# A change to a kernel

A Trainium2 kernel in raw Bass. Each change is traced through the code before it is run; then its result is given, and at the end why.

## The inputs

From the reference program:

~~~python
D_MODEL = 1024
BATCH = 1
SEQ = 256
DEPTH = 2
N_MEM = 256
HEAD_DIM = 64
MIX_WIDTH = D_MODEL
MEM_HEADS = 4
MEM_WIDTH = MEM_HEADS * HEAD_DIM
MAIN_WIDTH = MIX_WIDTH - MEM_WIDTH
SB_HEADS = MAIN_WIDTH // HEAD_DIM
CONV_WIDTH = 3
D_FF = -(-8 * D_MODEL // (3 * 256)) * 256
N_A_LAYERS = DEPTH // 2
N_B_LAYERS = DEPTH - N_A_LAYERS
BLOCK_Q = 128
EPS = 1e-6
CHUNK = 64
N_META = 16
Q_BLOCK = 128
N_MIXERS = 3
NEG_INF = -1e30
REL_BUCKETS = 32
REL_MAX_DIST = 128
REL_HEADS = 16
D_FF_2 = 2816
A_HEADS = 8
A_HD = 64
A_VD = 2 * A_HD
B_HEADS = 16
B_Q_RANK = 256
B_KV_RANK = 256
B_VD = 64
IDX_HEADS = 8
IDX_DIM = 64
TOPK_MAX = 256
C_Q_HEADS = 16
C_KV_HEADS = 2
C_GROUP = C_Q_HEADS // C_KV_HEADS
C_HD = 64
WINDOW = 128
WINDOW_CHUNKS = -(-WINDOW // CHUNK)
C_BEHIND = WINDOW_CHUNKS * CHUNK
_drawn_inputs = setup_inputs
def setup_inputs(seed=0):
    out = dict(first_inputs(seed))
    for name, value in second_inputs(seed + 1).items():
        if name != "x":
            out[name + "_2"] = value
    return out
def setup_inputs(seed=0):
    import zlib
    import numpy as np
    out = dict(_drawn_inputs(seed))
    spreads = {}
    factors = {'kv_norm': 2.742, 'mem_norm': 5.979, 'b_q_norm_2': 8.0}
    for name, (base, spread) in spreads.items():
        noise = np.random.default_rng([zlib.crc32(name.encode()), seed]).standard_normal(out[name].shape)
        drawn = base * np.exp(spread * noise) if base else spread * noise
        out[name] = __import__('jax').numpy.asarray(drawn.astype(out[name].dtype))
    for name, factor in factors.items():
        out[name] = (out[name] * factor).astype(out[name].dtype)
    return out
~~~

## The kernel

This version passes the check below. Parts that the changes do not touch are left out, as marked.

~~~python
from contextlib import ExitStack
import numpy as np
import concourse.bass as bass
from concourse import mybir
F32 = mybir.dt.float32
F32R = mybir.dt.float32r
ACT = mybir.ActivationFunctionType
ALU = mybir.AluOpType
AX = mybir.AxisListType
P = 128
D = 1024
KT = D // P
SEQ = 256
META = 16
TOK = META + SEQ
REAL = slice(META, TOK)
# ... lines 17 to 19 left out
HD = 64
# ... lines 21 to 24 left out
HEADS = 16
# ... lines 26 to 33 left out
LOG = KEYS_A + TOK + META
# ... lines 35 to 73 left out
def two_blocks(nc, A, out):
    st, chunks = plan()
    ctx = ExitStack()
    def sb(name, shape, dt=F32, where=ctx):
        return where.enter_context(nc.sbuf_tensor(name, shape, dt))
    def sem(name):
        return ctx.enter_context(nc.semaphore(name))
    with ctx:
        x = sb("x", [P, KT, TOK])
        xg_hi, xg_lo = sb("xg_hi", [P, KT, TOK], F32R), sb("xg_lo", [P, KT, TOK], F32R)
        with ExitStack() as ph:
            uv_hi = sb("uv_hi", [P, 2, HEADS, HD], F32R, ph)
            with ExitStack() as sub:
                uv = sb("uv", [P, 2, HEADS, HD], F32, sub)
# ... lines 88 to 93 left out
        ident, ones, halves, tri = (sb(n, [P, P]) for n in ("ident", "ones", "halves", "tri"))
        eps, gains, small = sb("eps", [P, 1]), sb("gains", [P, P + KT]), sb("small", [P, 4])
# ... lines 96 to 121 left out
                rbT, brow = sb("rbT", [HEADS, 32], F32, ph), sb("brow", [HEADS, SPAN], F32, ph)
        bias = sb("bias", [P, HEADS, LOG])
        with ExitStack() as ph:
            act2_hi, act2_lo = sb("act2_hi", [P, FT, TOK], F32R, ph), sb("act2_lo", [P, FT, TOK], F32R, ph)
            gate2, up2 = sb("gate2", [P, 2, TOK], F32, ph), sb("up2", [P, 2, TOK], F32, ph)
        with ExitStack() as ph:
            aqkv = sb("aqkv", [P, 2, 3, TOK], F32, ph)
            asq, avn = sb("asq", [P, 2, TOK], F32, ph), sb("avn", [P, 3, P], F32, ph)
            al, apd = sb("al", [P, 2, LOG], F32, ph), sb("apd", [P, LOG], F32, ph)
            anm, asm, ars = (sb(n, [P, 3, 2], F32, ph) for n in ("anm", "asm", "ars"))
            apt, apt0 = sb("apt", [P, 384], F32, ph), sb("apt0", [P, TOK], F32, ph)
            osq, oln, oy = (sb(n, [P, TOK], F32, ph) for n in ("osq", "oln", "oy"))
            asq_hi, asq_lo = (sb(n, [P, 2, TOK], F32R, ph) for n in ("asq_hi", "asq_lo"))
            halves_r = sb("halves_r", [P, P], F32R, ph)
        with ExitStack() as ph:
            kk = sb("kk", [P, 2, TOK], F32, ph)
            kk_hi, kk_lo = sb("kk_hi", [P, 2, TOK], F32R, ph), sb("kk_lo", [P, 2, TOK], F32R, ph)
            cq_hi, cq_lo = sb("cq_hi", [P, 2, SEQ], F32R, ph), sb("cq_lo", [P, 2, SEQ], F32R, ph)
            kid, wi, top = sb("kid", [P, TOK], F32, ph), sb("wi", [P, 2, 8], F32, ph), sb("top", [P, 2, 8], F32, ph)
            rel, score, vb = sb("rel", [P, 2, LOGB], F32, ph), sb("score", [P, LOGB], F32, ph), sb("vb", [P, 3, D], F32, ph)
            lq, rq = sb("lq", [P, 4], F32, ph), sb("rq", [P, 2, 4], F32, ph)
            bpt0, pair_rows = sb("bpt0", [P, SEQ], F32, ph), sb("pair_rows", [2 * META, 2], F32, ph)
            with ExitStack() as sub:
                ck, cks = (sb(n, [P, 2, TOK], F32, sub) for n in ("ck", "cks"))
                qi = sb("qi", [P, 4, SEQ], F32, sub)
                cq, cqs = (sb(n, [P, 2, SEQ], F32, sub) for n in ("cq", "cqs"))
                kd, kds, rck = (sb(n, [P, TOK], F32, sub) for n in ("kd", "kds", "rck"))
                rcq, rkd = sq[:, 0, :], sq[:, 1, :]
                wiT = sb("wiT", [8, SEQ], F32, sub)
                ckn = sb("ckn", [P, 2, TOK], F32, sub)
# ... lines 152 to 157 stand in the diff
        ot = bias[:, 0:5, :].rearrange("p h c -> p (h c)")[:, 0:2 * D].rearrange("p (t n) -> p t n", n=D)
        gated_sq, gated_ssq = gate1, up1[:, 0, :]
        meta_sq, meta_ssq = up1[:, 1, 0:KT * META], up1[:, 1, KT * META:KT * META + META]
        final_rstd, input_ssq = sq[:, 0, :], sq[:, 1, :]
        bank = ctx.enter_context(nc.psum_tensor("bank", [P, 8, 512], F32))
        scratch = nc.dram_tensor("bias_rows", [HEADS, SPAN], F32, kind="Internal").ap()
        skewed = nc.dram_tensor("bias_copies", [P, HEADS, SPAN], F32, kind="Internal").ap()
        landed = [sem(f"landed{s}") for s in range(2)]
        head_ready, rest_ready = sem("head_ready"), sem("rest_ready")
        half_head, half_rest = sem("half_head"), sem("half_rest")
        gate_landed = [sem(f"gate_landed{s}") for s in range(2)]
        gate_head, gate_rest, gate_used = sem("gate_head"), sem("gate_rest"), sem("gate_used")
        tile_head, tile_rest = sem("tile_head"), sem("tile_rest")
        stick_head, wo2_tile, diff_head = sem("stick_head"), sem("wo2_tile"), sem("diff_head")
        first_in = [[sem(f"first_in{c}{q}") for q in range(3)] for c in range(2)]
        second_head, second_rest = sem("second_head"), [sem(f"second_rest{c}") for c in range(2)]
        rows_summed, diag_ready = sem("rows_summed"), sem("diag_ready")
        x_copied, others_read = sem("x_copied"), sem("others_read")
        weights_used, drained = sem("weights_used"), sem("drained")
        parts, parts_read = sem("parts"), sem("parts_read")
        x_in, meta_in, vec_first, vec_in = (sem(n) for n in ("x_in", "meta_in", "vec_first", "vec_in"))
        mem_in = [sem(f"mem_in{half}") for half in range(2)]
        rb_in, rows_built, rows_stored, rows_copied = (sem(n) for n in ("rb_in", "rows_built", "rows_stored", "rows_copied"))
        uv_in, bias_cleared, bias_in, bias_ready = sem("uv_in"), sem("bias_cleared"), sem("bias_in"), sem("bias_ready")
        ident_ready, consts, causal_ready = sem("ident_ready"), sem("consts"), sem("causal_ready")
        vecs_turned, gains_ready, meta_turned = sem("vecs_turned"), sem("gains_ready"), sem("meta_turned")
        turned, meta_hi, input_ready = sem("turned"), sem("meta_hi"), sem("input_ready")
        lam_dots, lam_exp = sem("lam_dots"), sem("lam_exp")
        sq_ready, ssq_ready, xg_hi_ready, xg_ready = sem("sq_ready"), sem("ssq_ready"), sem("xg_hi_ready"), sem("xg_ready")
        stats_done, ln_done, rstd_ready = sem("stats_done"), sem("ln_done"), sem("rstd_ready")
# ... lines 188 to 199 left out
        i_cqs, i_cq_sum, i_rcq, i_cq, i_cq_hi, i_cq_ready = (sem(n) for n in ("i_cqs", "i_cq_sum", "i_rcq", "i_cq", "i_cq_hi", "i_cq_ready"))
# ... lines 201 to 206 left out
        b_sq, b_sums, b_rq, b_logits, b_max, b_exp = (sem(n) for n in ("b_sq", "b_sums", "b_rq", "b_logits", "b_max", "b_exp"))
# ... lines 208 to 249 left out
        class FeedForward:
            def __init__(self, n, cols, feeds, scale, hi, lo, gate, up, act_cols):
                self.n, self.cols, self.feeds, self.scale = n, cols, feeds, scale
# ... lines 253 to 293 left out
        def _(sp):
            def tiles(w, lo=0, hi=None):
                w = w if hi is None else w[:, lo:hi]
# ... lines 297 to 313 left out
            def mixer(stage, *columns):
                for c in range(stage.count):
                    if stage is not st["mem0"]:
# ... lines 317 to 369 left out
            def load_bias(i):
                for col, q0, rows in ((COL_A, META, P), (COL_B, META + P, P), (COL_M, 0, META)):
                    windows = bass.AP(skewed.tensor, TOK - 1 - q0, [[HEADS * SPAN - 1, rows], [SPAN, HEADS], [1, width(col)]])
                    sp.dma_start(bias[0:rows, bass.ds(2 * i, 2), col], windows[:, bass.ds(2 * i, 2), :]).then_inc(bias_in, 16)
# ... lines 374 to 417 left out
        def _(gp):
            steps = [0]
            def settle(ins):
                steps[0] += 1
                ins.then_inc(g_step, 1)
                gp.wait_ge(g_step, steps[0])
            def split(g, a, b):
                slot, t = g % 2, slice(a, b)
                gp.wait_ge(head_ready, g + 1)
                return gp.tensor_tensor(w_lo[slot][:, t], raw[slot][:, t], w_hi[slot][:, t].bitcast(F32), ALU.subtract)
            gp.memset(eps[:, :], EPS)
            gp.memset(ones[:, :], 1.0)
            gp.memset(halves[:, :], 0.0)
            gp.memset(vis[:, :], 0.0)
            settle(gp.memset(ident[:, :], 0.0))
            gp.affine_select(out=ident[:, :], in_=ident[:, :], compare_op=ALU.not_equal, fill=1.0, base=0,
                             pattern=[[-1, P]], channel_multiplier=1).then_inc(ident_ready, 1)
            settle(gp.affine_select(out=tri[:, :], in_=ones[:, :], compare_op=ALU.is_ge, fill=0.0, base=0,
                                    pattern=[[-1, P]], channel_multiplier=1))
            settle(gp.memset(halves[0:HD, 0:HD], 1.0))
            settle(gp.memset(halves[HD:P, HD:P], 1.0))
            settle(gp.memset(vis[0:HD, META + HD:KEYS_A], NEG))
            settle(gp.memset(vis[0:HD, KEYS_A + TOK - HD:LOGB], NEG))
# ... lines 441 to 453 left out
            def clear_ssq(e):
                gp.wait_ge(stats_done, e)
                settle(gp.memset(ssq[:, :], 0.0))
            def sum_squares(e, d, s):
# ... lines 458 to 461 left out
                gp.tensor_tensor(ssq[:, c], ssq[:, c], sq[:, s, c], ALU.add).then_inc(ssq_ready, 1)
            def sums(e, meanwhile=None):
# ... lines 464 to 477 left out
            def split_uv():
                gp.wait_ge(uv_hi_ready, 1)
                gp.tensor_tensor(uv_lo[:, :, :, :], uv[:, :, :, :], uv_hi[:, :, :, :].bitcast(F32), ALU.subtract).then_inc(uv_ready, 1)
            def input_sums():
                clear_ssq(5)
                settle(gp.memset(gated_ssq, 0.0))
                with gp.Fori(0, KT // 2) as i:
                    for s in range(2):
# ... lines 486 to 488 left out
                        gp.tensor_tensor(ssq[:, REAL], ssq[:, REAL], sq[:, s, REAL], ALU.add).then_inc(ssq_ready, 1)
                        gp.wait_ge(sq_ready, n + 2)
                        gp.tensor_tensor(gated_ssq, gated_ssq, gated_sq[:, s, :], ALU.add).then_inc(ssq_ready, 1)
# ... lines 492 to 497 left out
            gp.tensor_tensor(w_lo[1][:, n:2 * n], raw[1][:, n:2 * n], w_hi[1][:, n:2 * n].bitcast(F32),
                             ALU.subtract).then_inc(second_rest[1], 1)
# ... lines 500 to 509 left out
            def feed_forward(f):
                with gp.Fori(0, FT // 2) as i:
                    for s in range(2):
# ... lines 513 to 518 left out
                        gp.tensor_tensor(tile(f.lo, c, f.act_cols), up, tile(f.hi, c, f.act_cols).bitcast(F32),
                                         ALU.subtract).then_inc(act_ready, 1)
                if f.feeds == 5:
                    gp.wait_ge(bias_in, 8 * 48)
                    settle(gp.memset(bias[0:HD, :, META + HD:KEYS_A], NEG))
                    gp.memset(bias[0:HD, :, KEYS_A + TOK - HD:KEYS_A + TOK], NEG).then_inc(bias_ready, 1)
                    input_sums()
                else:
                    sums(f.feeds, split_uv if f.n == 4 else None)
            def split_chunks(layer):
                for c in SHARED[layer]:
                    g = st[f"mem{layer}"].first + c
                    gp.wait_ge(rest_ready, g)
                    if layer and c >= 4:
                        t = slice(0, KT * P)
                        gp.wait_ge(stick_head, c - 3)
                        gp.tensor_tensor(w_lo[g % 2][:, t], raw[g % 2][:, t], w_hi[g % 2][:, t].bitcast(F32), ALU.subtract)
# ... lines 536 to 539 left out
            sums(2)
# ... lines 541 to 544 left out
            gp.tensor_copy(ones_r[:, :], ones[:, :]).then_inc(tri_ready, 1)
            settle(gp.memset(causal[:, :], 0.0))
# ... lines 547 to 550 left out
            split_chunks(1)
            gp.wait_ge(y_ready, 2 * KT)
            gp.memset(bias[:, :, COL_M], 0.0).then_inc(bias_cleared, 1)
            sums(4)
            feed_forward(ffns[1])
            g, n = st["up2"].first + 2, KT * P
            gp.wait_ge(rest_ready, g)
            split(g, n, 3 * n // 2)
            gp.wait_ge(gate_rest, ffns[2].acts + 3)
            split(g, 3 * n // 2, 2 * n).then_inc(rest_ready, 1)
            feed_forward(ffns[2])
            gp.wait_ge(weights_used, st["diff"].first)
            gp.tensor_copy(halves_r[:, :], halves[:, :])
            gp.memset(apt0[:, :], 0.0)
            gp.memset(avn[:, 0, :], 0.0).then_inc(padded, 1)
            for c in range(2, 8):
                g, n = st["diff"].first + c, KT * P
                gp.wait_ge(rest_ready, g)
                split(g, n, 2 * n)
                gp.wait_ge(tile_rest, first_tiles(st["diff"], c))
                split(g, 2 * n, 3 * n).then_inc(rest_ready, 1)
            g = st["wo2"].first + 1
            gp.wait_ge(tile_head, 5)
            gp.tensor_tensor(w_lo[g % 2][:, 0:n], raw[g % 2][:, 0:n], w_hi[g % 2][:, 0:n].bitcast(F32), ALU.subtract).then_inc(wo2_tile, 1)
            sums(8)
            feed_forward(ffns[3])
            for r in range(2):
                gp.dma_start(uv[:, r, :, :], A["b_w_uv_2"][0][:, r * P:(r + 1) * P, :].rearrange("h p n -> p h n")).then_inc(uv_in, 16)
            feed_forward(ffns[4])
            gp.wait_ge(weights_used, st["win"].first + 1)
# ... lines 581 to 588 stand in the diff
                gp.tensor_tensor(ckn_lo[:, :, t], ckn[:, :, 0:META], ckn_hi[:, :, t].bitcast(F32), ALU.subtract)
            t = slice(2 * META, META + TOK)
            gp.tensor_tensor(ckn_lo[:, :, t], ckn[:, :, REAL], ckn_hi[:, :, t].bitcast(F32), ALU.subtract).then_inc(i_low_keys, 1)
            gp.wait_ge(rest_ready, st["uq"].first + 1)
            split(st["uq"].first + 1, 0, st["uq"].size).then_inc(rest_ready, 1)
            for c in range(2):
                add_squares(c)
                if c == 0:
                    split(st["uq"].first + 2, 0, st["uq"].size).then_inc(rest_ready, 1)
            gp.wait_ge(i_kk, 2)
            gp.tensor_tensor(kk_lo[:, :, :], kk[:, :, :], kk_hi[:, :, :].bitcast(F32), ALU.subtract).then_inc(i_low_keys, 1)
            gp.wait_ge(i_mask, 1)
            for c in range(1, 8):
                for col in (COL_A, COL_B):
                    ins = gp.tensor_tensor(bias[:, 2 * c:2 * c + 2, col], bias[:, 2 * c:2 * c + 2, col], across(score[:, col], 2), ALU.add)
                ins.then_inc(i_masked, 1)
                if c == 1:
                    split(st["uq"].first + 3, 0, st["uq"].size).then_inc(rest_ready, 1)
                if c < 7:
                    add_squares(c + 1)
            sums(11)
            feed_forward(ffns[5])
        ADD = 2 * MT + 2
        mem_units = [[(st[f"mem{l}"].first + j, 2 * l + j, j) for j in range(2)] for l in range(2)]
        def attends(kind, u):
            return {"mem": u if u < 2 else u, "stick": 4 + u, "diff": 4 + MT + u, "uq": 12 + MT + u}[kind]
        @block.scalar
        def _(act):
            steps = [0]
            def settle(ins):
                steps[0] += 1
                ins.then_inc(a_step, 1)
                act.wait_ge(a_step, steps[0])
# ... lines 622 to 650 left out
            def gained(e, d, src):
                for t, (hi, _, gain, c) in enumerate(prep_targets[e]):
                    ins = act.activation(tile(hi, d, c), src, ACT.Copy, scale=column(gains, gain + d))
# ... lines 654 to 658 left out
            def inverse_rms(e):
# ... lines 660 to 663 left out
                act.activation(lnv[:, c], stats_bank(e), ACT.Ln, bias=eps[:, 0:1], scale=1.0 / D).then_inc(ln_done, 1)
                act.wait_ge(ln_done, e + 1)
                act.activation(rstd_m[:, c] if e == 0 else rstd[:, c], lnv[:, c], ACT.Exp, scale=-0.5).then_inc(rstd_ready, 1)
# ... lines 667 to 716 left out
            def mem_chain(u, split_next=None):
                act.wait_ge(m_max, u + 1)
                for q in range(4):
                    exps = mem_exps(q)
                    ins = act.activation(exps, exps, ACT.Exp, bias=nm1[:, q:q + 1], accum_out=sm1[:, q:q + 1])
# ... lines 722 to 734 left out
            def stick_chain(u):
                act.wait_ge(s_masked, u + 1)
                settle(act.activation(sl[:, :, :], zm[:, :, :], ACT.Abs))
                settle(act.activation(sl[:, :, :], sl[:, :, :], ACT.Exp, scale=-1.0))
                act.activation(soft_tail, sl[:, :, :], ACT.Ln, bias=ones[:, 0:1]).then_inc(s_log, 1)
# ... lines 740 to 769 left out
            def diff_mixer():
# ... lines 771 to 784 left out
                def squares(i):
# ... lines 786 to 790 left out
                for i in range(10):
                    h, b = i - 1, i - 2
                    if 0 <= h < 8:
                        act.wait_ge(a_sums, h + 1)
                        settle(act.activation(qk_norms, qk_norms, ACT.Ln, bias=eps[:, 0:1], scale=1.0 / HD))
                        act.activation(qk_norms, qk_norms, ACT.Exp, scale=-0.5).then_inc(a_rms, 1)
# ... lines 797 to 811 left out
                    if i == 7:
                        squares(7)
# ... lines 814 to 822 left out
                    if i < 7:
                        squares(i)
                        act.wait_ge(a_sq, i + 1)
                        act.activation(asq_hi[:, :, :], asq[:, :, :], ACT.Copy).then_inc(a_sq_hi, 1)
                    if 0 <= h < 8:
                        act.wait_ge(a_max, h + 1)
                        for t, c in enumerate((COL_A, COL_B, COL_M)):
                            for m in range(2):
                                ins = act.activation(al[:, m, c], al[:, m, c], ACT.Exp, bias=anm[:, t, m:m + 1], accum_out=asm[:, t, m:m + 1])
                        ins.then_inc(a_exp, 1)
                    if b >= 0:
                        act.wait_ge(a_osum, b + 1)
                        settle(act.activation(oln[:, :], bank[:, 3, 0:TOK], ACT.Ln, bias=eps[:, 0:1], scale=1.0 / P))
                        act.activation(oln[:, :], oln[:, :], ACT.Exp, scale=-0.5).then_inc(a_orms, 1)
# ... lines 837 to 841 left out
            def values(n):
# ... lines 843 to 847 left out
                if n < 2:
                    for e in range(2):
                        heads = bank[0:2 * META, VALUE_BANKS[n], :].rearrange("p (h e n) -> p h e n", e=2, n=HD)[:, :, e, :]
                        to = vb[0:2 * META, 0, half * 512:(half + 1) * 512].rearrange("p (h e n) -> p h e n", e=2, n=HD)[:, :, e, :]
                        ins = act.activation(to, heads, ACT.Copy, scale=pair_rows[:, e:e + 1])
# ... lines 853 to 855 left out
            def index():
# ... lines 857 to 861 left out
                settle(act.activation(rcq[:, 0:SEQ], bank[:, 6, 0:SEQ], ACT.Ln, bias=eps[:, 0:1], scale=1.0 / 256))
                act.activation(rcq[:, 0:SEQ], rcq[:, 0:SEQ], ACT.Exp, scale=-0.5).then_inc(i_rcq, 1)
# ... lines 864 to 870 left out
                act.activation(rkd[:, :], bank[:, 7, 0:TOK], ACT.Ln, bias=eps[:, 0:1], scale=1.0 / HD)
                settle(act.activation(rck[:, :], bank[:, 5, 0:TOK], ACT.Ln, bias=eps[:, 0:1], scale=1.0 / 256))
                act.activation(rkd[:, :], rkd[:, :], ACT.Exp, scale=-0.5)
                act.activation(rck[:, :], rck[:, :], ACT.Exp, scale=-0.5).then_inc(i_rms, 1)
# ... lines 875 to 879 left out
                for h in range(8):
                    if h == 2:
                        for r in range(2):
                            ins = act.activation(kk[:, r, :], ckn[:, r, :], ACT.Copy, scale=column(gains, G_BQ + r))
                        ins.then_inc(i_kk, 1)
                        for r in range(2):
                            ins = act.activation(kk_hi[:, r, :], ckn[:, r, :], ACT.Copy, scale=column(gains, G_BQ + r))
                        ins.then_inc(i_kk, 1)
                        values(0)
                    act.wait_ge(i_dot, h + 1)
                    if h >= 2:
                        act.wait_ge(i_score, 2 * h - 2)
                    act.activation(rel[:, h % 2, :], bank[:, INDEX_BANKS[h % 4], 0:LOGB], ACT.Relu, scale=HD ** -0.5).then_inc(i_rel, 1)
            def pick_mixer():
                index()
                first = st["uq"].first
                banks = bank[:, 0:2, :].rearrange("p a (b q) -> p (a b) q", q=SEQ)
                for i in range(11):
                    if i < 8:
                        act.wait_ge(weights_used, first + i + 1)
                        if i < SPLIT_FROM:
                            act.activation(queries(i), banks, ACT.Copy)
                        else:
                            act.activation(queries(i)[:, :, 0:P], banks[:, :, 0:P], ACT.Copy)
                            act.activation(late_queries(i)[0], banks[:, :, P:SEQ], ACT.Copy)
                        if i >= 2:
                            act.wait_ge(b_sums, i - 1)
                        act.activation(qs[:, i % 2, :, :], banks, ACT.Square).then_inc(drained, 1)
                    if i == 0:
                        for n in (1, 2, 3):
                            values(n)
                    if i >= 4:
                        act.wait_ge(b_o, i - 3)
# ... lines 913 to 919 stand in the diff
                    if i == 1:
                        for n in (4, 5):
                            values(n)
                    if 2 <= i < 10:
                        c = i - 2
                        act.wait_ge(b_max, c + 1)
                        for t, col in enumerate((COL_A, COL_B)):
                            for e in range(2):
                                p = bl[:, c % 3, col, e]
                                ins = act.activation(p, p, ACT.Exp, bias=bnm[:, c % 2, t, e:e + 1],
                                                     accum_out=bsm[:, c % 2, t, e:e + 1])
                        ins.then_inc(b_exp, 1)
                    if i >= 3:
                        act.wait_ge(b_turned, i - 2)
                        act.activation(bpt[:, :, :], bank[:, 5:7, 0:384], ACT.Copy)
                        act.activation(bpt0[0:2 * META, :], bank[0:2 * META, 7, 0:SEQ], ACT.Copy).then_inc(b_pt, 1)
                    if i == 7:
                        split_ahead(first + 7)
                tile_ahead(st["wo3"])
                act.wait_ge(b_o, 8)
                act.activation(y_hi[:, 7, REAL], bank[:, 2, HD:HD + SEQ], ACT.Copy).then_inc(y_hi_ready, 1)
            def second_tile(stage):
                g, t = stage.first + 2, slice(KT * P, 2 * KT * P)
                act.wait_ge(weights_used, g - 1)
                act.activation(w_hi[g % 2][:, t], raw[g % 2][:, t], ACT.Copy).then_inc(head_ready, 1)
            def out_projection(n):
                stage, e, c, _ = outs[n]
                for i in range(4):
                    if i == 0:
                        second_tile(stage)
# ... lines 950 to 959 left out
            def prepare_input(d, s):
# ... lines 961 to 963 left out
                act.activation(gated_sq[:, s, :], src, ACT.Square, scale=column(gains, G_FINAL + d)).then_inc(sq_ready, 1)
                act.activation(tile(xg_hi, d, REAL), src, ACT.Copy, scale=column(gains, G_REBASE + d)).then_inc(xg_hi_ready, 1)
            def input_rms():
                act.wait_ge(stats_done, 6)
                act.activation(lnv[:, REAL], stats_bank(5), ACT.Ln, bias=eps[:, 0:1], scale=1.0 / D).then_inc(ln_done, 1)
                act.wait_ge(ln_done, 6)
                act.activation(final_rstd[:, REAL], lnv[:, REAL], ACT.Exp, scale=-0.5).then_inc(rstd_ready, 1)
                act.wait_ge(input_ready, 1)
                act.activation(lnv[:, :], input_ssq, ACT.Ln, bias=eps[:, 0:1], scale=1.0 / D).then_inc(ln_done, 1)
                act.wait_ge(ln_done, 7)
                act.activation(rstd[:, :], lnv[:, :], ACT.Exp, scale=-0.5).then_inc(rstd_ready, 1)
            def feed_forward(f):
# ... lines 976 to 1009 left out
                if f.feeds == 5:
                    act.wait_ge(act_ready, f.acts + FT)
                    act.activation(meta_sq.rearrange("p (d m) -> p d m", m=META), x[:, :, 0:META], ACT.Square)
                    for d in range(KT):
                        ins = act.activation(xg_hi[:, d, 0:META], x[:, d, 0:META], ACT.Copy, scale=column(gains, G_FFN1 + d))
# ... lines 1015 to 1051 left out
        def _(v):
            steps = [0]
            def settle(ins):
                steps[0] += 1
                ins.then_inc(v_step, 1)
                v.wait_ge(v_step, steps[0])
            def split(stage, pair, s):
# ... lines 1059 to 1064 left out
                v.tensor_tensor(w_lo[slot][:, 0:n], raw[slot][:, 0:n], w_hi[slot][:, 0:n].bitcast(F32), ALU.subtract).then_inc(rest_ready, 1)
            def split_gate(ups, pair, s):
                slot = (ups.first + s) % 2
                v.wait_ge(gate_head, ups.acts + 2 * pair + s + 1)
                v.tensor_tensor(w_lo[slot][:, GATE], raw[slot][:, GATE], w_hi[slot][:, GATE].bitcast(F32), ALU.subtract).then_inc(gate_rest, 1)
            def split_up(ups, pair, s):
                slot = (ups.first + s) % 2
                v.wait_ge(head_ready, ups.first + 2 * pair + s + 1)
                v.tensor_tensor(w_lo[slot][:, UP], raw[slot][:, UP], w_hi[slot][:, UP].bitcast(F32), ALU.subtract).then_inc(rest_ready, 1)
# ... lines 1074 to 1076 left out
            def prepare(e, d, s, src):
                if prep_targets[e]:
                    v.wait_ge(xg_hi_ready, xg_first[e] + (d // 2 * 2 + 2 if e < 2 else d + 1))
                for t, (hi, lo, gain, cols) in enumerate(prep_targets[e]):
                    ins = v.scalar_tensor_tensor(out=tile(lo, d, cols), in0=src, scalar=column(gains, gain + d),
                                                 in1=tile(hi, d, cols).bitcast(F32), op0=ALU.mult, op1=ALU.subtract)
                    if t == len(prep_targets[e]) - 1:
                        ins.then_inc(xg_ready, 1)
            def tile_ahead(n):
                slot = (outs[n][0].first + 2) % 2
                v.wait_ge(tile_head, (3, 4, 6, 7)[n])
                v.tensor_tensor(w_lo[slot][:, AHEAD], raw[slot][:, 0:KT * P], w_hi[slot][:, AHEAD].bitcast(F32),
                                ALU.subtract).then_inc(tile_rest, 1)
            def first_tile_of(g):
                t = slice(0, KT * P)
                v.wait_ge(diff_head, g - st["diff"].first - 1)
                v.tensor_tensor(w_lo[g % 2][:, t], raw[g % 2][:, t], w_hi[g % 2][:, t].bitcast(F32), ALU.subtract).then_inc(tile_rest, 1)
# ... lines 1094 to 1097 left out
            def split_first_tile(g):
                v.wait_ge(tile_head, g + 1)
                v.tensor_tensor(w_lo[g][:, first_tile], raw[g][:, first_tile], w_hi[g][:, first_tile].bitcast(F32),
                                ALU.subtract).then_inc(tile_rest, 1)
            def spread(e, sums):
                for t in range(2):
                    ins = v.tensor_scalar(diag[:, e, t, :], ident[:, :], sums[:, t:t + 1], None, ALU.mult)
# ... lines 1105 to 1111 left out
            settle(v.tensor_tensor(row_sums[:, 0, :], row_sums[:, 0, :], row_sums[:, 1, :], ALU.add))
# ... lines 1113 to 1115 left out
            v.tensor_tensor(w_lo[0][:, second_tile_of], raw[0][:, second_tile_of], w_hi[0][:, second_tile_of].bitcast(F32),
                            ALU.subtract).then_inc(second_rest[0], 1)
# ... lines 1118 to 1125 left out
            def copy_others():
# ... lines 1127 to 1130 left out
                settle(v.tensor_copy(x[:, :, 0:META], bank[:, 5, 0:KT * META].rearrange("p (d m) -> p d m", m=META)))
                v.sem_inc(others_read, 1)
            def other_inputs():
# ... lines 1134 to 1138 left out
                settle(v.tensor_tensor(lprod[:, 1, :], lamb[:, 2, :], lamb[:, 3, :], ALU.mult))
                v.tensor_reduce(dots[:, :], lprod[:, :, :], AX.X, ALU.add).then_inc(lam_dots, 1)
            def lambda_ends():
                v.wait_ge(lam_exp, 1)
                settle(v.tensor_tensor(lam[:, :], edots[:, 0:1], edots[:, 1:2], ALU.subtract))
                settle(v.tensor_scalar(lam[:, :], lam[:, :], 0.8 - 0.6, -1.0, ALU.add, ALU.mult))
            def take(stage, u, p, to, src, factor, scale=None):
# ... lines 1146 to 1149 left out
                if scale:
                    ins = v.scalar_tensor_tensor(out=to, in0=src, scalar=scale, in1=factor, op0=ALU.mult, op1=ALU.mult)
# ... lines 1152 to 1154 left out
            def mem_chain(u, take, split_next):
# ... lines 1156 to 1159 left out
                settle(v.reciprocal(rs1[:, :], sm1[:, :]))
# ... lines 1161 to 1166 left out
            def stick_chain(u, take):
# ... lines 1168 to 1170 left out
                v.scalar_tensor_tensor(out=zm[:, :, :], in0=bank[:, 4:6, 0:384], scalar=HD ** -0.5, in1=across(causal[:, :], 2),
                                       op0=ALU.mult, op1=ALU.add).then_inc(s_masked, 1)
                take(0)
                v.wait_ge(s_log, u + 1)
                v.scalar_tensor_tensor(out=spl_hi[:, :, :], in0=zm[:, :, :], scalar=0.0, in1=soft_tail,
                                       op0=ALU.max, op1=ALU.add).then_inc(s_soft_hi, 1)
                settle(v.scalar_tensor_tensor(out=soft_tail, in0=zm[:, :, :], scalar=0.0, in1=soft_tail, op0=ALU.max, op1=ALU.add))
                v.tensor_tensor(spl_lo[:, :, :], soft_tail, spl_hi[:, :, :].bitcast(F32), ALU.subtract).then_inc(s_soft_lo, 1)
                take(1)
                v.wait_ge(s_tails, u + 1)
                v.tensor_tensor(zm[:, :, :], zm[:, :, :], bank[:, 6:8, 0:384], ALU.subtract).then_inc(s_loga, 1)
                take(2)
            def pair_end(y_n, d):
                v.wait_ge(y_hi_ready, y_n + 1)
                v.tensor_tensor(y_lo[:, d, REAL], bank[:, 3, 0:SEQ], y_hi[:, d, REAL].bitcast(F32), ALU.subtract).then_inc(y_ready, 1)
            def convolve(j):
                s = j % 2
                settle(v.tensor_tensor(cu[:, s, 2:SEQ + 2], qkv[:, s, 1, :], qkv[:, s, 2, :], ALU.mult))
                taps = [gains[:, G_CONV + k * MT + j:G_CONV + k * MT + j + 1] for k in range(3)]
                settle(v.tensor_scalar(cy[:, s, :], cu[:, s, 0:SEQ], taps[0], None, ALU.mult))
                for k in (1, 2):
                    settle(v.scalar_tensor_tensor(out=cy[:, s, :], in0=cu[:, s, k:SEQ + k], scalar=taps[k], in1=cy[:, s, :],
                                                  op0=ALU.mult, op1=ALU.add))
                v.tensor_tensor(cy[:, s, :], cy[:, s, :], qkv[:, s, 0, :], ALU.mult).then_inc(y_full, 1)
            def first_mixers(layer, e):
# ... lines 1196 to 1200 left out
                def take_part(u, p):
                    if u < 2:
                        factor, scale = (rstd_m[:, :], None) if p < 2 else (rstd[:, REAL], HD ** -0.5)
                        take(m, u, p, qkv[:, u % 2, (1, 2, 0)[p], :], bank[:, p, 0:SEQ], factor, scale)
# ... lines 1205 to 1215 left out
                for c in range(2 + MT):
# ... lines 1217 to 1233 left out
                    else:
# ... lines 1235 to 1240 left out
                        v.tensor_tensor(y_lo[:, c - 2, REAL], cy[:, c % 2, :], y_hi[:, c - 2, REAL].bitcast(F32), ALU.subtract).then_inc(y_ready, 1)
# ... lines 1242 to 1244 left out
            def diff_mixer():
# ... lines 1246 to 1255 left out
                def rest_of_output(b):
                    v.wait_ge(y_hi_ready, 2 * KT + b + 1)
                    v.tensor_tensor(y_lo[:, b, :], oy[:, :], y_hi[:, b, :].bitcast(F32), ALU.subtract).then_inc(y_ready, 1)
                for i in range(10):
# ... lines 1260 to 1270 left out
                    if 0 <= h < 8:
# ... lines 1272 to 1277 left out
                        settle(v.tensor_tensor(al[:, :, :], bank[:, 6:8, 0:LOG], bias[:, h:HEADS:8, :], ALU.add))
# ... lines 1279 to 1281 left out
                        if h == 7:
# ... lines 1283 to 1285 left out
                            v.tensor_tensor(w_lo[g % 2][:, t], raw[g % 2][:, t], w_hi[g % 2][:, t].bitcast(F32), ALU.subtract).then_inc(rest_ready, 1)
                    if i != 7:
                        take_part(1)
                    if i < 7:
# ... lines 1290 to 1292 left out
                        v.tensor_tensor(asq_lo[:, :, :], asq[:, :, :], asq_hi[:, :, :].bitcast(F32), ALU.subtract).then_inc(a_sq_lo, 1)
                    if 0 <= h < 8:
                        v.wait_ge(a_exp, h + 1)
                        settle(v.reciprocal(ars[:, :, :], asm[:, :, :]))
                        settle(v.tensor_scalar(ars[:, :, 1], ars[:, :, 1], lam[:, 0:1], None, ALU.mult))
                        for t, c in tiles:
                            ins = v.tensor_scalar(apd[:, c], al[:, 1, c], ars[:, t, 1:2], None, ALU.mult)
                        settle(ins)
                        for t, c in tiles:
                            ins = v.scalar_tensor_tensor(out=apd[:, c], in0=al[:, 0, c], scalar=ars[:, t, 0:1], in1=apd[:, c],
                                                         op0=ALU.mult, op1=ALU.add)
# ... lines 1304 to 1315 left out
            def index():
# ... lines 1317 to 1329 left out
                v.tensor_tensor(cq_lo[:, :, :], cq[:, :, :], cq_hi[:, :, :].bitcast(F32), ALU.subtract).then_inc(i_cq_ready, 1)
                v.tensor_reduce(pair_rows[:, :], ident[0:2 * META, 0:2 * META].rearrange("p (m e) -> p e m", e=2), AX.X, ALU.add).then_inc(rows_paired, 1)
# ... lines 1332 to 1347 left out
                for h in range(8):
                    v.wait_ge(i_rel, h + 1)
                    for t, c in tiles:
                        if h:
                            v.wait_ge(i_score, 2 * h - 1 + t)
                        v.scalar_tensor_tensor(out=score[:, c], in0=rel[:, h % 2, c], scalar=wi[:, t, h:h + 1],
                                               in1=(score if h else vis)[:, c], op0=ALU.mult, op1=ALU.add).then_inc(i_score, 1)
# ... lines 1355 to 1364 left out
                for t, c in tiles:
                    ins = v.tensor_tensor(bias[:, 0:2, c], bias[:, 0:2, c], across(score[:, c], 2), ALU.add)
                settle(ins)
            def pick_mixer():
# ... lines 1369 to 1372 left out
                def low_queries(c):
                    hi, lo = late_queries(c)
                    v.wait_ge(drained, first + c + 1)
                    v.tensor_tensor(lo, banks[:, :, P:SEQ], hi.bitcast(F32), ALU.subtract).then_inc(b_q_lo, 1)
                def logits(c):
# ... lines 1378 to 1381 left out
                    for t, col, e in tiles:
                        ins = v.scalar_tensor_tensor(out=bl[:, c % 3, col, e], in0=bank[:, logit_bank(c) + e, col],
                                                     scalar=rq[:, c % 2, 2 * e + t:2 * e + t + 1], in1=bias[:, 2 * c + e, col], op0=ALU.mult, op1=ALU.add)
                    settle(ins)
# ... lines 1386 to 1390 left out
                def probs(c):
                    v.wait_ge(b_exp, c + 1)
                    settle(v.reciprocal(brs[:, c % 2, :, :], bsm[:, c % 2, :, :]))
# ... lines 1394 to 1396 left out
                for i in range(1, 12):
# ... lines 1398 to 1401 left out
                    if i >= 4:
                        v.wait_ge(y_hi_ready, 3 * KT + i - 3)
                        v.tensor_tensor(y_lo[:, i - 4, REAL], bank[:, 2, HD:HD + SEQ], y_hi[:, i - 4, REAL].bitcast(F32),
                                        ALU.subtract).then_inc(y_ready, 1)
# ... lines 1406 to 1415 left out
            def add_to_x(d, b, c, scale):
                return v.scalar_tensor_tensor(out=tile(x, d, c), in0=bank[:, b, 0:width(c)], scalar=scale, in1=tile(x, d, c),
                                              op0=ALU.mult, op1=ALU.add)
            def second_tile(n):
# ... lines 1420 to 1422 left out
                v.tensor_tensor(w_lo[g % 2][:, t], raw[g % 2][:, t], w_hi[g % 2][:, t].bitcast(F32), ALU.subtract).then_inc(rest_ready, 1)
            def out_projection(n):
# ... lines 1425 to 1440 left out
                for d in (6, 7):
                    v.wait_ge(sq_ready, summed(e) + d + 1)
                    v.wait_ge(ssq_ready, summed(e) + d)
                    v.tensor_tensor(ssq[:, c], ssq[:, c], sq[:, d % 2, c], ALU.add).then_inc(ssq_ready, 1)
                split_ahead(stage.first + 3)
            def input_rms():
                v.wait_ge(stats_done, 7)
                v.wait_ge(rstd_ready, 6)
                settle(v.tensor_tensor(input_ssq, stats_bank(6), final_rstd, ALU.mult))
                v.tensor_tensor(input_ssq, input_ssq, final_rstd, ALU.mult).then_inc(input_ready, 1)
                split_gate(st["up2"], 1, 0)
            def feed_forward(f, before_last=None):
# ... lines 1453 to 1460 left out
                if f.prep == 6:
                    settle(v.tensor_tensor(rstd[:, :], rstd[:, :], final_rstd, ALU.mult))
                if f.acts:
                    v.wait_ge(act_ready, f.acts)
                def split_halves():
                    slot, half = downs.first % 2, F // 2
                    for q, (there, count, signal) in enumerate(((half_head, f.n + 1, half_rest), (head_ready, downs.first + 1, rest_ready))):
                        t = slice(q * half, (q + 1) * half)
                        v.wait_ge(there, count)
                        v.tensor_tensor(w_lo[slot][:, t], raw[slot][:, t], w_hi[slot][:, t].bitcast(F32), ALU.subtract).then_inc(signal, 1)
# ... lines 1471 to 1497 left out
                if e == 5:
                    v.wait_ge(meta_hi, 1)
                    for d in range(KT):
                        v.scalar_tensor_tensor(out=xg_lo[:, d, 0:META], in0=x[:, d, 0:META], scalar=column(gains, G_FFN1 + d),
                                               in1=xg_hi[:, d, 0:META].bitcast(F32), op0=ALU.mult, op1=ALU.subtract)
                    v.tensor_reduce(meta_ssq, meta_sq.rearrange("p (d m) -> p m d", m=META), AX.X, ALU.add)
                    settle(v.memset(final_rstd[:, 0:META], 1.0))
                def down(d, s, next_weights=None):
                    v.wait_ge(weights_used, downs.first + d + 1)
                    add_to_x(d, 4 + s, f.cols, f.scale).then_inc(drained, 1)
# ... lines 1508 to 1540 left out
        def _(pe):
# ... lines 1542 to 1567 left out
            def stats(e):
# ... lines 1569 to 1571 left out
                mm(stats_bank(e), lhsT=ones[:, :], rhs=ssq[:, c], start=True, stop=True).then_inc(stats_done, 1)
            def input_stats():
                pe.wait_ge(ssq_ready, summed(7))
                pe.wait_ge(rstd_ready, 5)
                mm(stats_bank(5), lhsT=ones[:, :], rhs=ssq[:, REAL], start=True, stop=True).then_inc(stats_done, 1)
                mm(stats_bank(6)[:, 0:META], lhsT=ones[:, :], rhs=meta_ssq, start=True, stop=True)
                mm(stats_bank(6)[:, REAL], lhsT=ones[:, :], rhs=gated_ssq, start=True, stop=True).then_inc(stats_done, 1)
# ... lines 1579 to 1599 left out
            def row_stats(e):
# ... lines 1601 to 1603 left out
                for t in range(2):
                    ins = mm(stats_bank(e)[:, t * P:(t + 1) * P], lhsT=ones[:, :], rhs=diag[:, e, t, :], start=True, stop=True)
# ... lines 1606 to 1656 left out
            def stick_steps(j, g, q, mixer, y_n):
# ... lines 1658 to 1664 left out
                def tail_sums(spl):
                    for e in range(2):
                        mm(bank[:, 6 + e, 0:384], lhsT=tri_r[:, :], rhs=spl[:, e, :], start=spl is spl_hi, stop=False)
                    for e in range(2):
                        ins = mm(bank[:, 6 + e, P:SEQ], lhsT=ones_r[:, :], rhs=spl[:, e, SEQ:384], start=False, stop=spl is spl_lo)
# ... lines 1670 to 1787 left out
            def diff_steps(h):
                q = h % 2
                def sums():
# ... lines 1791 to 1837 left out
                def out_sums():
                    pe.wait_ge(a_osq, h + 1)
                    mm(bank[:, 3, 0:TOK], lhsT=ones[:, :], rhs=osq[:, :], start=True, stop=True).then_inc(a_osum, 1)
                return sums, turn_values, logits, turn_probs, outputs, out_sums
            def diff_mixer():
                stage, steps = st["diff"], [diff_steps(h) for h in range(8)]
                for i in range(8):
# ... lines 1845 to 1848 left out
                    sums, turn_values, logits, _, _, _ = steps[i - 1] if i else [None] * 6
                    _, _, _, turn_probs, outputs, out_sums = steps[i - 2] if i > 1 else [None] * 6
                    for step in (lambda: part(0), sums, lambda: part(1), turn_probs,
# ... lines 1852 to 1854 left out
                sums, turn_values, logits, turn_probs, outputs, out_sums = steps[7]
                early(2, 0, range(5))
                sums()
# ... lines 1858 to 1876 left out
            def index():
# ... lines 1878 to 1887 left out
                for p in range(3):
                    ins = product(bank[:, p, 0:TOK], (win + 1) % 2, p * KT * P, xg, ALL)
                    if p == 0:
                        pe.wait_ge(i_cqs, 1)
                        for r in range(2):
                            cq_sum = mm(bank[:, 6, 0:SEQ], lhsT=ones[:, :], rhs=cqs[:, r, :], start=r == 0, stop=r == 1)
# ... lines 1894 to 1905 left out
                for r in range(2):
                    ins = mm(bank[:, 5, 0:TOK], lhsT=ones[:, :], rhs=cks[:, r, :], start=r == 0, stop=r == 1)
# ... lines 1908 to 1925 left out
            def values(n):
# ... lines 1927 to 1935 left out
                for i, (c, u, r) in enumerate([(c, u, r) for c, u in ((ckn_hi, uv_hi), (ckn_hi, uv_lo), (ckn_lo, uv_hi)) for r in range(2)]):
                    if n == 0 and c is ckn_lo:
# ... lines 1938 to 1958 left out
                    pe.wait_ge(b_q_lo, c - SPLIT_FROM)
                latent_product(g, 0).then_inc(weights_used, 1)
            def pick_steps(c):
                def logits():
                    if c < 2:
                        pe.wait_ge(i_rel, 8)
                        pe.wait_ge(i_kk, 1)
                        pe.wait_ge(i_vb_out, 2 * c + 4)
                    else:
                        pe.wait_ge(b_max, c if c > 2 else 1)
                    pe.wait_ge(drained, st["uq"].first + c + 1)
                    for e in range(2):
                        for t, col in enumerate((COL_A, COL_B)):
                            for r in range(2):
                                to = bank[:, logit_bank(c) + e, col]
                                if t and c >= SPLIT_FROM:
                                    hi, lo = (q[:, 2 * e + r, :] for q in late_queries(c))
                                    if e + r == 0:
                                        pe.wait_ge(i_low_keys, 2)
                                        pe.wait_ge(b_q_lo, c - SPLIT_FROM + 1)
                                    mm(to, lhsT=hi, rhs=kk_hi[:, r, :], start=r == 0, stop=False)
                                    mm(to, lhsT=hi, rhs=kk_lo[:, r, :], start=False, stop=False)
                                    ins = mm(to, lhsT=lo, rhs=kk_hi[:, r, :], start=False, stop=r == 1)
                                else:
                                    ins = mm(to, lhsT=queries(c)[:, 2 * e + r, t * P:(t + 1) * P], rhs=kk[:, r, 0:width(col)],
                                             start=r == 0, stop=r == 1)
                                if e == 0:
                                    if c >= 3:
                                        pe.wait_ge(b_pt, c - 2)
                                    if c:
# ... lines 1989 to 1996 stand in the diff
                def turn_probs():
                    pe.wait_ge(b_p, c + 1)
                    pe.wait_ge(b_rq, min(c + 3, 8))
                    if c == 0:
                        pe.wait_ge(b_max, 2)
                        pe.wait_ge(i_vb_out, 6)
                    for e in range(2):
                        for i, a in enumerate((META, KEYS_A + META, KEYS_A + META + P)):
                            turn(bank[:, 5 + e, i * P:(i + 1) * P], bl[:, c % 3, a:a + P, e])
                    for i, a in enumerate((0, KEYS_A)):
                        ins = turn(bank[0:2 * META, 7, i * P:(i + 1) * P], bl[:, c % 3, a:a + META, :].rearrange("p m e -> p (m e)"))
                    ins.then_inc(b_turned, 1)
                def outputs():
                    pe.wait_ge(b_pt, c + 1)
                    pe.wait_ge(y_ready, 3 * KT + c)
                    probs = ((slice(HD, HD + SEQ), across(bpt0[:, :], 2)), (slice(HD, HD + SEQ), bpt[:, :, 0:SEQ]), (slice(HD + P, HD + SEQ), bpt[:, :, SEQ:384]))
                    for k, (cols, p) in enumerate(probs):
                        for e in range(2):
                            v = slice((2 * c + e) * HD, (2 * c + e + 1) * HD)
                            ins = mm(bank[half(e), 2, cols], lhsT=vb[:, k, v], rhs=p[:, e, :], start=k == 0, stop=k == 2)
                    ins.then_inc(b_o, 1)
                return logits, turn_probs, outputs
            def pick_mixer():
                index()
                steps = [pick_steps(c) for c in range(8)]
                LOGITS, TURN, OUTPUTS = range(3)
                for n in range(3, 6):
                    values(n)
                for i in range(1, 11):
# ... lines 2026 to 2113 left out
            def feed_forward(f, before_last=None):
                ups, downs, n = f.ups, f.downs, width(f.cols)
                late = f.prep not in (6, 9)
                def up(c, s, before=None, between=None):
# ... lines 2118 to 2127 left out
                    pieces = [range(KT)] if before is None else [range(KT - 2), range(KT - 2, KT)]
# ... lines 2129 to 2219 left out
~~~

## The check

Each version is built for the chip and then run in the instruction-level simulator with its race detector on. The run must end, and the outputs must be finite and agree with the reference within bounds. A version can fail by a data race, a semaphore race, a deadlock, NaN or inf, wrong values, a read of memory that it has not written, or a refusal by the build. The simulator fills memory that was never written with NaN and refuses most reads of bytes that still belong to an earlier tile.

## Change 1, to the kernel above

~~~diff
--- before.py
+++ after.py
@@ -152,6 +152,8 @@
                 ckn_hi, ckn_lo = (sb(n, [P, 2, META + TOK], F32R, sub) for n in ("ckn_hi", "ckn_lo"))
             with ExitStack() as sub:
                 qs = sb("qs", [P, 2, 4, SEQ], F32, sub)
+                qs_hi, qs_lo = (sb(n, [P, 2, SEQ], F32R, sub) for n in ("qs_hi", "qs_lo"))
+                ones_two = sb("ones_two", [P, 2], F32R, sub)
                 bl = sb("bl", [P, 3, LOGB, 2], F32, sub)
                 bnm, bsm, brs = (sb(n, [P, 2, 2, 2], F32, sub) for n in ("bnm", "bsm", "brs"))
                 bpt = sb("bpt", [P, 2, 384], F32, sub)
@@ -581,8 +583,14 @@
             gp.memset(bpt0[:, :], 0.0)
             gp.memset(vb[:, 0, :], 0.0).then_inc(padded, 1)
             def add_squares(c):
+                sums = qs[:, c % 2, 0:4:2, :]
                 gp.wait_ge(drained, st["uq"].first + c + 1)
-                gp.tensor_tensor(qs[:, c % 2, 0:4:2, :], qs[:, c % 2, 0:4:2, :], qs[:, c % 2, 1:4:2, :], ALU.add).then_inc(b_sq, 1)
+                settle(gp.tensor_tensor(sums, sums, qs[:, c % 2, 1:4:2, :], ALU.add))
+                if c:
+                    gp.wait_ge(b_sums, c)
+                settle(gp.tensor_copy(qs_hi[:, :, :], sums))
+                gp.tensor_tensor(qs_lo[:, :, :], sums, qs_hi[:, :, :].bitcast(F32), ALU.subtract).then_inc(b_sq, 1)
+            gp.tensor_copy(ones_two[:, :], ones[:, 0:2])
             gp.wait_ge(i_ckn_hi, 1)
             for e in range(2):
                 t = slice(e, 2 * META, 2)
@@ -913,7 +921,7 @@
                         act.activation(y_hi[:, i - 4, REAL], bank[:, 2, HD:HD + SEQ], ACT.Copy).then_inc(y_hi_ready, 1)
                     if 1 <= i < 9:
                         act.wait_ge(b_sums, i)
-                        settle(act.activation(lq[:, :], bank[:, 5, 384:388], ACT.Ln, bias=eps[:, 0:1], scale=1.0 / 256))
+                        settle(act.activation(lq[:, :], bank[:, 5, 384:392:2], ACT.Ln, bias=eps[:, 0:1], scale=1.0 / 256))
                         act.activation(rq[:, (i - 1) % 2, :], lq[:, :], ACT.Exp, scale=-0.5).then_inc(b_rq, 1)
                     if i < 7:
                         split_ahead(first + i)
@@ -1989,8 +1997,9 @@
                                         pe.wait_ge(b_rq, c)
                                     pe.wait_ge(b_sq, c + 1)
                                     n = 2 * t + r
-                                    sums = mm(bank[:, 5, 384 + n:385 + n], lhsT=qs[:, c % 2, n // 2 * 2, n % 2 * P:(n % 2 + 1) * P], rhs=ones[:, 0:1],
-                                              start=True, stop=True)
+                                    for squares in (qs_hi, qs_lo):
+                                        sums = mm(bank[:, 5, 384 + 2 * n:386 + 2 * n], lhsT=squares[:, n // 2, n % 2 * P:(n % 2 + 1) * P], rhs=ones_two[:, :],
+                                                  start=squares is qs_hi, stop=squares is qs_lo)
                         if e == 0:
                             sums.then_inc(b_sums, 1)
                     ins.then_inc(b_logits, 1)
~~~

### Trace

1. The diff, hunk by hunk.
 - Allocation: `qs_hi`, `qs_lo` ([P,2,SEQ] F32R, 2048 B per partition each) and `ones_two` ([P,2] F32R, 8 B) enter the second `sub`, between `qs` and `bl`.
 - GPSIMD: `add_squares` now settles its sum, waits on `b_sums` for c>0, writes `qs_hi`, then `qs_lo`, then increments `b_sq`. A copy into `ones_two` is issued before `gp.wait_ge(i_ckn_hi, 1)`.
 - ScalarE: `lq` reads `bank[:, 5, 384:392:2]` in place of 384:388.
 - TensorE: each of four sums becomes two F32R matmuls (hi, lo) into two columns, 384+2n to 386+2n.

2. Sum indices. n = 2t+r runs 0..3. `n // 2` picks the summed pair row (old row 0 or 2, now 0 or 1), and `n % 2` picks the query half. n=0 gives columns 384:386, n=3 gives 390:392. The strided read takes 384, 386, 388 and 390, four values for the four of `lq`. Within each n, hi starts and lo stops with no other start between them; the next `start=True` clears only bits, as the Trainium skill's PSUM page says, so finished sums keep their data. This is consistent.

3. Operands. SBUF feeds `lhsT` and `rhs`, both F32R, and the output is fp32 PSUM. GPSIMD touches only SBUF. `ones` was written and settled at the start of the GPSIMD program. No illegal engine or memory appears.

4. Does the new wait on `b_sums` close a cycle? add_squares(0) has none, so `b_sq` reaches 1 and logits(0) can give `b_sums` 1. add_squares(1) waits drained first+2 and then b_sums 1. logits(0) waits i_rel 8, i_kk 1, i_vb_out 4, drained first+1 and b_sq 1; none comes from GPSIMD after add_squares(1), unless logits(0) takes the `i_low_keys` 2 branch. That branch needs c >= SPLIT_FROM. The value of SPLIT_FROM is in a left-out line, but `if i < SPLIT_FROM` is a live case only for a value of at least 1, which keeps logits(0) out.
 Middle trip: add_squares(4), in GPSIMD iteration c=3, waits b_sums 4 from logits(3). logits(3) needs b_max 3, hence vector logits(2), which can need i_masked up to 2, given one iteration earlier. Last trip: add_squares(7) waits b_sums 7 from logits(6), which needs b_sq 7 from add_squares(6). No cycle is seen.

5. Reuse of the single-buffered `qs_hi` and `qs_lo`. add_squares(c) writes after b_sums >= c, and that increment rides on the last e==0 sum of logits(c-1). TensorE matmuls complete in program order, as the Trainium skill's tensor page states, so every earlier read is done. ScalarE refills `qs[i % 2]` after b_sums i-1, which follows b_sq i-1 and so GPSIMD's reads of that slot. The two settles order the sum, the copy and the subtract on the Q7 cores. This closes.

6. Addresses. The second `sub` is opened after the first closes, inside the same `ph`, so both start at one base S. Are the bytes under the new names free at their first write? First `sub`, bytes from S:
 - ck 0–2176, cks 2176–4352
 - qi 4352–8448
 - cq 8448–10496, cqs 10496–12544
 - kd 12544–13632, kds to 14720, rck to 15808
 - wiT to 16832, ckn to 19008, ckn_hi to 21312, ckn_lo to 23616.
 Second `sub` after the change:
 - qs 0–8192
 - qs_hi 8192–10240, qs_lo 10240–12288
 - ones_two 12288–12296
 - bl next, then the small tiles and bpt.
 Every size before `ones_two` is a multiple of 32 B, so usual padding does not move it. If the stack grew downward the two would overlap at the same distances.

7. `qs_hi` and `qs_lo` overlay the end of qi, cq and most of cqs. Their first write is in add_squares(0), after drained first+1, which ScalarE increments in `pick_mixer` after `index()` and hence after i_dot 8. By then the index products and the cq split that feeds them have ended. This early-write suspicion closes.

8. `ones_two` overlays cqs: (12288-10496)/4 = 448, which is `cqs[:, 1, 192:194]`. When is it written? GPSIMD runs `gp.wait_ge(weights_used, st["win"].first + 1)`, memset `bpt0`, memset `vb` with `padded`, then `gp.tensor_copy(ones_two[:, :], ones[:, 0:2])`, and only then `gp.wait_ge(i_ckn_hi, 1)`. The `def add_squares` between them issues nothing.
 By the pattern `weights_used, first + i + 1` for chunk i, the count win.first+1 means only chunk 0 of `win` is used.

9. When is cqs live? TensorE in `index` runs `product(bank[:, p, 0:TOK], (win + 1) % 2, ...)`, the slot of chunk 1, and after p == 0 does `pe.wait_ge(i_cqs, 1)` and `mm(bank[:, 6, 0:SEQ], lhsT=ones[:, :], rhs=cqs[:, r, :], ...)`. For r=1 this reads all of `cqs[:, 1, :]`, including columns 192 and 193. The read lies inside chunk 1, after the count GPSIMD waited for.

10. Is there any other order? For GPSIMD to write after the read, it would need a wait on the cq sum or something later; the last wait ahead of the copy is weights_used win.first+1. For the write to precede the cqs producer, that producer would need a GPSIMD signal issued after the copy; `padded` is attached to the `vb` memset before the copy, and the next signals come after i_ckn_hi. The line that writes cqs is left out, but it must precede i_cqs and cannot learn of the copy through `padded`.
 So GPSIMD's write and the cqs write and read are unordered. Either a square sum gets 1.0 in columns 192–193, or the square values replace the ones that logits(0) later uses.

11. Remaining places. bl and bpt move up 4096 B plus padding. `bl[:, 2]` and bpt reach over ckn_hi and ckn_lo, but are written only after logits(2) or turned probabilities, which TensorE issues after `values`. The second `sub` ends near 25.4 KiB (decimal 25448 B plus padding) against 23616 B for the first, so the peak may grow by about 1.8 KB; the total cannot be formed from the printed allocations. A refusal for space stays possible but unshown.

12. Weighing. Arithmetic, PSUM columns, F32R operands, the `b_sums` handshake and the buffer reuse hold. The fault is where `ones_two` lies and how early it is filled: its bytes belong to cqs while cqs is being produced and summed, and no semaphore orders the two. That is a data race on any schedule, met in `index` before any wrong sum reaches an output. The forecast is a data race on SBUF between the `ones_two` copy and the accesses to cqs.

Verdict before the run: it fails with a data race (chance of passing: 6 in 100).

### Result

The version failed with a data race.

~~~text
RaceCondition: Single-core race (core 0)
WRITE(cqs) without proper synchronization with prior op WRITE(ones_two) which is Pool instruction #411, but this WRITE is only synchronized with Pool instructions through #408.
Prior Instruction I-1487 :  PL TensorCopy out=[dt.float32r@ones_two_set:[[2, 128], [1, 2]]] in=[dt.float32@ones_set:[[128, 128], [1, 2]]] 
Current Instruction I-3387 : ACT Activation wait:S[drained]>=187 out=[dt.float32@cqs_set:[[512, 128], [1, 512]]] in=[dt.float32@cq_set:[[512, 128], [1, 512]], 0, 1, 0] func=ActivationFunctionType.Square  update:S[i_cqs]++1
~~~

## Trying a fix

Steps 8 to 10 found this. Pool instruction #411 is the `ones_two` copy; ScalarE's I-3387, which raises `i_cqs`, writes `cqs` knowing Pool only through #408. The copy must follow `index()`, which the `drained` wait in `add_squares(0)` supplies, still ahead of `b_sq`.

~~~diff
--- before.py
+++ after.py
@@ -586,4 +586,6 @@
                 sums = qs[:, c % 2, 0:4:2, :]
                 gp.wait_ge(drained, st["uq"].first + c + 1)
+                if c == 0:
+                    gp.tensor_copy(ones_two[:, :], ones[:, 0:2])
                 settle(gp.tensor_tensor(sums, sums, qs[:, c % 2, 1:4:2, :], ALU.add))
                 if c:
@@ -591,5 +593,4 @@
                 settle(gp.tensor_copy(qs_hi[:, :, :], sums))
                 gp.tensor_tensor(qs_lo[:, :, :], sums, qs_hi[:, :, :].bitcast(F32), ALU.subtract).then_inc(b_sq, 1)
-            gp.tensor_copy(ones_two[:, :], ones[:, 0:2])
             gp.wait_ge(i_ckn_hi, 1)
             for e in range(2):
~~~

ScalarE raises `drained` to first+1 only after `index()`, so the `cqs` write and TensorE's reads are over, and `b_sq` still covers the copy before the first sum. No wait or byte is added. The risk is a fault the first race hid: `bl` and the small tiles now overlay `ckn`, `ckn_hi` and `ckn_lo`, or the new `b_sums` wait meets a left-out line. The printed order of `values` before the logits speaks against the first. Chance of passing: 85 in 100.

The patched version passed the check.

The pass confirms that the copy's place was the fault and that the `b_sums` wait and the larger second `sub` are accepted by the check, though not on a chip. The patch cures the race and keeps every part of the change. It gives up only filling `ones_two` early, before the `drained` wait. Allocating it in the outer `ph` beside `bpt0` would be another place to mend.

## Why change 1 failed

The rule, from the message, is that two writes to the same bytes by different engines need a semaphore order between them. Before the change, the Pool writes issued ahead of `gp.wait_ge(i_ckn_hi, 1)` went to `bpt0` and `vb`, which lie in the outer `ph` and share no bytes with the first `sub`.

A chip could be harmed too: by the Trainium skill's overview, engines run in parallel and meet only through semaphores. A late copy would put 1.0 into the squares, and an early one would be overwritten before `rhs=ones_two[:, :]` reads it.

The trace in hindsight. Steps 6, 8, 9 and 10 decided it, and they hold: the overlay, the early copy and the missing order. The recount gives 12288 - 10496 = 1792 B and 1792/4 = 448, as step 8 says. Step 11 writes 25.4 KiB where 25448 B is about 24.9 KiB, and its 4096 B leaves out the 8 B of `ones_two`.

Step 10 rested on the left-out line that writes `cqs`; the message shows it as ScalarE's Square. Step 8's reading of the `win` count was by pattern. Step 4 leaned on left-out SPLIT_FROM and vector lines, and step 11 left space open; the patched version keeps the allocations, the `b_sums` wait and the matmul pairs, which settles both for the check.

To carry over. When a new buffer is put into a scope that reuses an earlier scope's bytes, place it by its offset and check that its first write, even of a constant, is ordered after the last use of the old buffer there, by a wait of its own or through a chain of waits.
